# A change to a kernel

A Trainium2 kernel in raw Bass. Each change is traced through the code before it is run; then its result is given, and at the end why.

## The inputs

From the reference program:

~~~python
D_MODEL = 1024
BATCH = 1
SEQ = 512
DEPTH = 1
D_MIX = D_MODEL
D_ATTN = D_MIX // 2
D_CONV = D_MIX - D_ATTN
N_HEADS = 8
HEAD_DIM = D_ATTN // N_HEADS
CONV_WIDTH = 3
MOBA_BLOCK = 256
MOBA_TOPK = 3
Q_CHUNK = 64
ROPE_THETA = 10000.0
EPS = 1e-6
NEG = -1e30
kernel_name = "hymba_moba_shortconv_adaln_block"
_drawn_inputs = setup_inputs
def setup_inputs(seed: int = 0) -> dict:
    key = jax.random.key(seed)
    ks = jax.random.split(key, 13)
    d_in_cols = 4 * D_ATTN + 4 * D_CONV
    x = jax.random.normal(ks[0], (BATCH, SEQ, D_MODEL), jnp.float32)
    c = jax.random.normal(ks[1], (BATCH, D_MODEL), jnp.float32)
    offsets = jax.random.randint(ks[2], (BATCH, 1), 0, 1024, dtype=jnp.int32)
    positions = jnp.arange(SEQ, dtype=jnp.int32)[None, :] + offsets
    w_ada = jax.random.normal(ks[3], (D_MODEL, 3 * D_MODEL), jnp.float32) * (0.5 * D_MODEL ** -0.5)
    b_ada = 0.01 * jax.random.normal(ks[4], (3 * D_MODEL,), jnp.float32)
    g_norm = 1.0 + 0.02 * jax.random.normal(ks[5], (D_MODEL,), jnp.float32)
    w_in = jax.random.normal(ks[6], (D_MODEL, d_in_cols), jnp.float32) * D_MODEL ** -0.5
    w_conv = jax.random.normal(ks[7], (CONV_WIDTH, D_CONV), jnp.float32) * CONV_WIDTH ** -0.5
    g_attn_out = 1.0 + 0.02 * jax.random.normal(ks[8], (D_ATTN,), jnp.float32)
    g_conv_out = 1.0 + 0.02 * jax.random.normal(ks[9], (D_CONV,), jnp.float32)
    w_out = jax.random.normal(ks[10], (D_MIX, D_MODEL), jnp.float32) * D_MIX ** -0.5
    g_final = 1.0 + 0.02 * jax.random.normal(ks[11], (D_MODEL,), jnp.float32)
    return {"x": x, "c": c, "positions": positions, "w_ada": w_ada, "b_ada": b_ada,
            "g_norm": g_norm, "w_in": w_in, "w_conv": w_conv, "g_attn_out": g_attn_out,
            "g_conv_out": g_conv_out, "w_out": w_out, "g_final": g_final}
def setup_inputs(seed=0):
    import zlib
    import numpy as np
    out = dict(_drawn_inputs(seed))
    spreads = {}
    factors = {'b_ada': 6.272, 'g_norm': 7.543, 'g_attn_out': 8.0, 'g_conv_out': 8.0, 'g_final': 2.824}
    for name, (base, spread) in spreads.items():
        noise = np.random.default_rng([zlib.crc32(name.encode()), seed]).standard_normal(out[name].shape)
        drawn = base * np.exp(spread * noise) if base else spread * noise
        out[name] = __import__('jax').numpy.asarray(drawn.astype(out[name].dtype))
    for name, factor in factors.items():
        out[name] = (out[name] * factor).astype(out[name].dtype)
    return out
~~~

## The kernel

This version passes the check below. Parts that the changes do not touch are left out, as marked.

~~~python
import concourse.bass as bass
from concourse import mybir
from contextlib import ExitStack
F32 = mybir.dt.float32
F32R = mybir.dt.float32r
I32 = mybir.dt.int32
ALU = mybir.AluOpType
ACT = mybir.ActivationFunctionType
P = 128
BANK = 512
HD = 64
TAPS = 3
EPS = 1e-6
MASKED = 1e30
PI = 3.141592653589793
TWO_PI_INV = 1.0 / (2.0 * PI)
ROUND = 1.5 * 2.0 ** 23
PI_BELOW = 3.1415925
C_B, C_GN, C_GA, C_GC, C_WC, C_SIGN, C_INVF, N_PRM = 0, 24, 32, 36, 40, 52, 64, 96
UNITS = ["H0", "B0", "Q1", "K1", "ZC0", "ZA0", "C1", "H1", "B1", "ZC1", "Q2", "K2", "ZA1",
         "C2", "H2", "B2", "Q3", "K3", "ZC2", "C3", "H3", "B3", "ZC3", "ZA2", "ZA3"]
U = {name: n for n, name in enumerate(UNITS)}
NU = len(UNITS)
W_CONV0, W_ATTN0, NSLOT = NU, NU + 4, NU + 8
HEAD_W = 896
def two_pi_pieces(bits, low):
    pieces, rest, unit = [], 2.0 * PI, 2.0 ** (3 - bits)
    while unit >= low:
        piece = int(rest / unit) * unit
        if piece:
            pieces.append(piece)
        rest -= piece
        unit /= 2.0 ** bits
    return pieces
def build(nc, x, c, pos, prm_d, ada0_d, ada_d, whead_d, wslots_d, gfin_d, out):
    S, D = x.shape
    KT, TT, NP = D // P, S // P, 4
    assert S == BANK and KT == 8 and TT == 4 and D == 2 * BANK
    NADA = KT + 4
    S_AT = {3: 0, 2: 512, 0: 896, 1: 1024}
    T_AT = {0: 0, 1: 512, 3: 896, 2: 1024}
    S_ORDER = [2, 0, 3, 1]
    TRI = 1280
    SB, TB = [2 * BANK, 5 * BANK], 5 * BANK
    V_BANK = [3, 4, 5, 6]
    PIECES = [(0, 0, 512, 5), (0, 512, 1024, 6), (1, 0, 512, 7), (1, 512, 1024, 4), (2, 0, 512, 1),
              (2, 512, 1024, 0), (3, 0, 512, 2), (3, 512, 768, 3), (3, 768, 1024, 5)]
    gate_d = nc.dram_tensor("gate_row", [P, KT], F32, kind="Internal").ap()
    CONV = PIECES[:7] + [(3, 512, 1024, 3)]
    NC = len(CONV)
    with ExitStack() as ctx:
        cursor = [(nc.sbuf_base + 31) // 32 * 32]
        def at(name, offset, shape, dt=F32):
            return nc.alloc_sbuf_tensor_at(name, [P, *shape], dt, offset=offset)
        def room(size):
            offset = cursor[0]
            cursor[0] = (offset + size + 31) // 32 * 32
            return offset
        def sb(name, shape, dt=F32):
            size = 4
            for n in shape:
                size *= n
            return at(name, room(size), shape, dt)
        def sem(name):
            return ctx.enter_context(nc.semaphore(name))
# ... lines 66 to 71 left out
        w_hi = [at(f"w_hi{i}", base + 8192 * i, [D], F32R) for i in range(6)]
# ... lines 73 to 75 left out
        cos_t, sin_t = sb("cos_t", [S]), sb("sin_t", [S])
# ... lines 77 to 81 left out
        posf = at("posf", base + 4096 + 1024, [TT])
        sin_k, cos_k = at("sin_k", base + 8192, [TT, P]), at("cos_k", base + 10240, [TT, P])
# ... lines 84 to 102 left out
        ada = [at(f"ada{i}", base + 8192 * i, [2, D]) for i in range(4)]
# ... lines 104 to 113 left out
        gate = sb("gate", [D])
        mod_junk = at("mod_junk", base, [D])
        base = cursor[0]
        gfin = sb("gfin", [D])
        c_bc = at("c_bc", base, [D])
        prm = sb("prm", [N_PRM])
        posi = sb("posi", [TT], I32)
        gs, sh, b1 = sb("gs", [KT]), sb("sh", [KT]), sb("b1", [KT])
        acc = sb("acc", [KT])
        gcol = sb("gcol", [KT])
        ssx, ssx_e, rstd = sb("ssx", [TT]), sb("ssx_e", [TT]), sb("rstd", [TT])
        nhalf = sb("nhalf", [8])
        rmin, psums, prec = sb("rmin", [8]), sb("psums", [8]), sb("prec", [8])
        ssy, rsy = sb("ssy", [2, TT]), sb("rsy", [2, TT])
        ss2, fin_e, fin = sb("ss2", [16]), sb("fin_e", [TT]), sb("fin", [TT])
        assert cursor[0] <= nc.sbuf_usable_end, (cursor[0], nc.sbuf_usable_end)
        ps = ctx.enter_context(nc.psum_tensor("ps", [P, 8 * BANK], F32))
        def bank(b, lo=0, hi=BANK, p0=0, p1=P):
            return ps[p0:p1, b * BANK + lo:b * BANK + hi]
        c_in, pos_in, prm_in, gfin_in = sem("c_in"), sem("pos_in"), sem("prm_in"), sem("gfin_in")
        x_in = [sem(f"x_in{m}") for m in range(TT)]
        a0_in = [sem(f"a0_in{i}") for i in range(2)]
        ada_in = [sem(f"ada_in{i}") for i in range(4)]
        raw_in = [sem(f"raw_in{i}") for i in range(3)]
        x2_in, out_done = [sem(f"x2_in{m}") for m in range(TT)], sem("out_done")
        out_left = sem("out_left")
        pool_step, ident_ok, mask_ok, ones_ok, u0_ok = (sem("pool_step"), sem("ident_ok"), sem("mask_ok"),
                                                        sem("ones_ok"), sem("u0_ok"))
        c_silu, cb_out, cb_ok = sem("c_silu"), sem("cb_out"), sem("cb_ok")
        x_sq, x_rstd, x_norm, x_norm3, x_tr = sem("x_sq"), sem("x_rstd"), sem("x_norm"), sem("x_norm3"), sem("x_tr")
        angle, trig_k, trig_tr, trig_ok = sem("angle"), sem("trig_k"), sem("trig_tr"), sem("trig_ok")
        mod_step, mod_ok, b1_ok = sem("mod_step"), sem("mod_ok"), sem("b1_ok")
        h_ok, hhi_ok, hlo_ok = sem("h_ok"), sem("hhi_ok"), sem("hlo_ok")
        hw_hi0, hw_hi, hw_lo, chunk_done, head_out = sem("hw_hi0"), sem("hw_hi"), sem("hw_lo"), sem("chunk_done"), sem("head_out")
# ... lines 148 to 157 left out
        READ_BY = {"C": c_copy, "H": u_ok, "B": y_conv, "ZC": zc_ok, "ZA": za_ok}
# ... lines 159 to 166 left out
        def raw_place(r):
            return raw[r % 3], raw_in[r % 3], 16 * (r // 3 + 1)
        def slot_place(n):
            if n >= W_ATTN0:
                return wa_hi[:, n - W_ATTN0, :], wa_lo[:, n - W_ATTN0, :]
            i = (n + 4) % 6
            return w_hi[i][:, :], w_lo[i][:, :]
        def emptied(n):
            kind, p = UNITS[n][:-1], int(UNITS[n][-1])
            if kind in "QK":
                return rope_m, 2 * p + (2 if kind == "K" else 1)
            return READ_BY[kind], p + 1
        def ada_place(j):
            i = j % 4 if j < KT else j % 2
            before = [jj for jj in range(1, j) if (jj % 4 if jj < KT else jj % 2) == i]
            return ada[i], ada_in[i], 16 * (len(before) + 1)
        def group(g):
            return (yc_raw, yc_hi, yc_lo) if g == 0 else (ya_raw, ya_hi, ya_lo)
# ... lines 185 to 188 left out
        def _(sp):
            def load_raw(r, src, wide):
                dst, arrived, _ = raw_place(r)
                if 3 <= r < KT + 3:
                    sp.wait_ge(hw_lo, r - 2)
                elif r >= KT + 3:
                    sp.wait_ge(s_lo, r - KT - 2)
                sp.dma_start(dst[:, 0:wide], src).then_inc(arrived, 16)
            def load_ada(j):
                dst, arrived, _ = ada_place(j)
                if j >= 4:
                    sp.wait_ge(mod_step, 2 * ((j - 4 if j < 10 else j - 2) + 1))
                sp.dma_start(dst[:, :, :], ada_d[j - 1]).then_inc(arrived, 16)
            for m in range(TT):
                sp.dma_start(xt[:, m, :], x[m * P:(m + 1) * P, :]).then_inc(x_in[m], 16)
            for two in range(2):
                sp.dma_start(ada[0][:, two, :], ada0_d[two]).then_inc(a0_in[two], 16)
            for j in range(KT):
                load_raw(j, whead_d[j], HEAD_W)
                if j + 1 < KT:
                    load_ada(j + 1)
            def heads_together(dst, src, done):
                for of, to in ((0, 0), (32, 64), (64, 32), (96, 96)):
                    sp.dma_start(dst[to:to + 32, :, :].bitcast(F32), src[of:of + 32, :, :].bitcast(F32)).then_inc(done, 16)
            def regroup_q(p):
                sp.wait_ge(q_split, p + 1)
                sp.wait_ge(qk_lo, 2 * p + 1)
                sp.wait_ge(scores, 6 * p)
                heads_together(qd, qt, dup_q)
            def regroup_k(p):
                sp.wait_ge(k_split, p + 1)
                sp.wait_ge(qk_lo, 2 * p + 2)
                sp.wait_ge(scores, 6 * p)
                heads_together(kd, kt, dup_k)
            for n in range(NSLOT):
# ... lines 224 to 233 left out
                if n == NU - 1:
# ... lines 235 to 237 left out
                    sp.dma_start(gfin[:, :], gfin_d.partition_broadcast(P)).then_inc(gfin_in, 16)
            sp.wait_ge(scores, 3 * 2 * NP)
            for m in range(TT):
                sp.dma_start(x2[:, m, :], x[m * P:(m + 1) * P, :]).then_inc(x2_in[m], 16)
            for m in range(TT - 1):
                sp.wait_ge(fin_left, m + 1)
                sp.wait_ge(fin_right, m + 1)
                sp.dma_start(out[m * P:(m + 1) * P, :], x2[:, m, :]).then_inc(out_done, 16)
            m = TT - 1
            for i, lo in enumerate((BANK, BANK + 2 * P)):
                sp.wait_ge(fin_right, TT + i)
                sp.dma_start(out[m * P:(m + 1) * P, lo:lo + 2 * P], x2[:, m, lo:lo + 2 * P]).then_inc(out_done, 16)
            sp.wait_ge(out_done, 16 * (TT + 1))
            sp.wait_ge(out_left, 32)
        @block.scalar
        def _(act):
            nc.scalar.dma_start(crow[0:1, :], c).then_inc(c_in, 16)
            nc.scalar.dma_start(posi[:, :], pos).then_inc(pos_in, 16)
            nc.scalar.dma_start(prm[:, :], prm_d).then_inc(prm_in, 16)
            act.wait_ge(c_in, 16)
            nc.scalar.activation(crow[0:1, :], crow[0:1, :], ACT.Silu).then_inc(c_silu, 1)
            def square_x(m):
                act.wait_ge(x_in[m], 16)
                if m:
                    act.wait_ge(x_sq, m)
                nc.scalar.activation(x_junk[:, :], xt[:, m, :], ACT.Square, scale=D ** -0.5,
                                     accum_out=ssx[:, m:m + 1]).then_inc(x_sq, 1)
            def head_w(j):
                src, arrived, count = raw_place(j)
                act.wait_ge(arrived, count)
                if j >= 4:
                    act.wait_ge(chunk_done, j - 3)
                nc.scalar.activation(w_hi[j % 4][:, 0:HEAD_W], src[:, 0:HEAD_W], ACT.Copy).then_inc(hw_hi, 1)
            def slot(n):
                src, arrived, count = raw_place(KT + n)
                act.wait_ge(arrived, count)
                if 2 <= n < 5:
                    act.wait_ge(chunk_done, n + 3)
                elif n == 5:
                    act.wait_ge(head_out, 7)
                elif n >= W_ATTN0:
                    act.wait_ge(unit_out, NU)
                elif n >= 6:
                    act.wait_ge(unit_out, n - 5)
                nc.scalar.activation(slot_place(n)[0], src[:, :], ACT.Copy).then_inc(s_hi, 1)
            square_x(0)
            square_x(1)
            square_x(2)
            act.wait_ge(angle, angle_steps)
            for src, dst in ((ang, sin_k), (turns, cos_k)):
                nc.scalar.activation(dst[:, :, :].rearrange("p m (r f) -> p m r f", r=4),
                                     src[:, :, :].unsqueeze(2).broadcast_to([P, TT, 4, 32]), ACT.Sin).then_inc(trig_k, 1)
            square_x(3)
            act.wait_ge(trig_tr, 1)
            nc.scalar.activation(sin_t[:, :], bank(2), ACT.Copy, scale=prm[:, C_SIGN:C_SIGN + 1]).then_inc(trig_ok, 1)
            def scale_last_x(lo, hi):
                nc.scalar.activation(xt[:, TT - 1, lo:hi], xt[:, TT - 1, lo:hi], ACT.Copy, scale=rstd[:, TT - 1:TT]
                                     ).then_inc(x_norm3, 1)
            act.wait_ge(x_rstd, TT)
            scale_last_x(0, P)
            for j in range(KT):
# ... lines 299 to 305 left out
                act.wait_ge(x_tr, j + 1)
                if j >= 2:
                    act.wait_ge(hlo_ok, j - 1)
                nc.scalar.activation(h_hi[:, j], bank(0), ACT.Identity, scale=gs[:, j:j + 1],
                                     bias=sh[:, j:j + 1]).then_inc(hhi_ok, 1)
                if j == 0:
                    scale_last_x(P, D)
                    act.wait_ge(trig_tr, 2)
                    nc.scalar.activation(cos_t[:, :], bank(3), ACT.Copy).then_inc(trig_ok, 1)
                nc.scalar.activation(h32[:, j % 2], bank(0), ACT.Identity, scale=gs[:, j:j + 1],
                                     bias=sh[:, j:j + 1]).then_inc(h_ok, 1)
                if j >= KT - 2:
                    slot(j - (KT - 2))
            def q_high(p):
                act.wait_ge(rope_r, 2 * p + 1)
                act.wait_ge(dup_q, 64 * p)
                nc.scalar.activation(qt[:, 0], rq[:, :], ACT.Copy, scale=-(HD ** -0.5)).then_inc(q_split, 1)
            def k_high(p):
                act.wait_ge(rope_r, 2 * p + 2)
                act.wait_ge(dup_k, 64 * p)
                nc.scalar.activation(kt[:, 0], rk[:, :], ACT.Copy).then_inc(k_split, 1)
            def value_high(m):
                act.wait_ge(head_out, 3 + m)
                nc.scalar.activation(v2[:, m, :, 0:HD], bank(V_BANK[m]).rearrange("p (h d) -> p h d", d=HD),
                                     ACT.Copy).then_inc(v_hi, 1)
            def copy_c(p):
                if p == 0:
                    act.wait_ge(head_out, 7)
                else:
                    act.wait_ge(unit_out, U[f"C{p}"] + 1)
                    act.wait_ge(u_ok, p)
                nc.scalar.activation(cz[:, :], bank(7 if p == 0 else U[f"C{p}"] % 2), ACT.Copy).then_inc(c_copy, 1)
            def silu(name):
                n, p = U[name], int(name[2])
                to, ok, used = (zc, zc_ok, yc_gated) if name[1] == "C" else (za, za_ok, ya_gated)
                act.wait_ge(unit_out, n + 1)
                act.wait_ge(used, p)
                nc.scalar.activation(to[:, :], bank(n % 2), ACT.Silu).then_inc(ok, 1)
            def exponents(p, h):
                for n, i in enumerate(S_ORDER):
                    e = 4 * h + n
                    a, w = S_AT[i], P * (i + 1)
                    act.wait_ge(row_min, 8 * p + e + 1)
                    nc.scalar.activation(probs[h][:, a:a + w], probs[h][:, a:a + w], ACT.Exp, scale=-1.0,
                                         bias=rmin[:, e:e + 1], accum_out=psums[:, e:e + 1]).then_inc(exps, 1)
            def probs_high(p, h):
                act.wait_ge(p_tr, 2 * p + h + 1)
                act.wait_ge(pv_out, 2 * p + h)
                nc.scalar.activation(pt_hi[:, :], ps[:, TB:TB + TRI], ACT.Copy).then_inc(p_hi, 1)
            def other_half(p, h):
                act.wait_ge(pv_out, 2 * p + h + 1)
                act.wait_ge(y_attn, 2 * p)
                src = bank(2, p0=64, p1=128) if h == 0 else bank(3, p0=0, p1=64)
                nc.scalar.activation(ytmp[64 * h:64 * h + 64, :], src, ACT.Copy).then_inc(y_tmp, 1)
            def square_y(g, p):
                if g == 0:
                    act.wait_ge(y_conv, p + 1)
                    src = yc[:, :]
                else:
                    act.wait_ge(y_attn, 2 * p + 2)
                    src = ya_raw[:, p]
                if p >= 2:
                    act.wait_ge(sq_add[g], p - 1)
                nc.scalar.activation(sqsum[:, g] if p == 0 else sq[:, g], src, ACT.Square).then_inc(sq_ok[g], 1)
            def y_high(g, p):
                if g == 0:
                    act.wait_ge(yc_gated, p + 1)
                    act.wait_ge(mod_step, 2 * NADA)
                else:
                    act.wait_ge(ya_gated, p + 1)
                    act.wait_ge(pv_out, 2 * NP)
                nc.scalar.activation(group(g)[1][:, p], group(g)[0][:, p], ACT.Copy).then_inc(y_hi, 1)
# ... lines 378 to 471 left out
            def square_out(e):
                m, lo, hi, _ = PIECES[e]
                act.wait_ge(x2_ok, NC + e + 1)
                if e:
                    act.wait_ge(x2_sq, e)
                nc.scalar.activation(sq_junk[:, 0:hi - lo], x2[:, m, lo:hi], ACT.Square, scale=D ** -0.5,
                                     accum_out=ss2[:, e:e + 1]).then_inc(x2_sq, 1)
            def scale_left(m):
                act.wait_ge(fin_rs, m + 1)
                act.wait_ge(x2_g, m + 1)
                nc.scalar.activation(x2[:, m, 0:BANK], x2[:, m, 0:BANK], ACT.Copy,
                                     scale=fin[:, m:m + 1]).then_inc(fin_left, 1)
# ... lines 484 to 497 left out
        def _(pool):
            nc.gpsimd.memset(ident[:, :], 0.0).then_inc(pool_step, 1)
            nc.gpsimd.memset(mask[:, :], 0.0).then_inc(pool_step, 1)
            nc.gpsimd.memset(nhalf[:, :], -0.5).then_inc(pool_step, 1)
            pool.wait_ge(pool_step, 1)
            nc.gpsimd.affine_select(out=ident[:, :], in_=ident[:, :], compare_op=ALU.not_equal, fill=1.0, base=0,
                                    pattern=[[-1, P]], channel_multiplier=1).then_inc(ident_ok, 1)
            pool.wait_ge(pool_step, 3)
            nc.gpsimd.affine_select(out=mask[:, S - P:S], in_=mask[:, S - P:S], compare_op=ALU.is_ge, fill=MASKED,
                                    base=0, pattern=[[-1, P]], channel_multiplier=1).then_inc(mask_ok, 1)
            for m in range(TT):
                pool.wait_ge(x_sq, m + 1)
                nc.gpsimd.tensor_scalar(ssx_e[:, m:m + 1], ssx[:, m:m + 1], EPS, None, ALU.add).then_inc(pool_step, 1)
                pool.wait_ge(pool_step, 4 + m)
                nc.gpsimd.tensor_tensor(rstd[:, m:m + 1], ssx_e[:, m:m + 1], nhalf[:, 0:1], ALU.pow
                                        ).then_inc(x_rstd, 1)
            def slot(n):
                src = raw_place(KT + n)[0]
                hi, lo = slot_place(n)
                pool.wait_ge(s_hi, n + 1)
                nc.gpsimd.tensor_tensor(lo, src[:, :], hi.bitcast(F32), ALU.subtract).then_inc(s_lo, 1)
            def add_square(g, p):
                pool.wait_ge(sq_ok[g], p + 1)
                if p >= 2:
                    pool.wait_ge(sq_add[g], p - 1)
                nc.gpsimd.tensor_tensor(sqsum[:, g], sqsum[:, g], sq[:, g], ALU.add).then_inc(sq_add[g], 1)
            def y_rstd(g):
                pool.wait_ge(ssq_ok, g + 1)
                nc.gpsimd.tensor_tensor(rsy[:, g, :], ssy[:, g, :], nhalf[:, 0:TT], ALU.pow).then_inc(rs_ok, 1)
            def y_low(p):
                pool.wait_ge(y_hi, p + 1)
                nc.gpsimd.tensor_tensor(yc_lo[:, p], yc_raw[:, p], yc_hi[:, p].bitcast(F32), ALU.subtract
                                        ).then_inc(yc_low_ok, 1)
# ... lines 531 to 566 left out
            for m in range(TT):
                if m < TT - 1:
                    pool.wait_ge(x2_sq, 2 * m + 1)
                    if m == 0:
                        pool.wait_ge(gfin_in, 16)
                    nc.gpsimd.tensor_tensor(x2[:, m, 0:BANK], x2[:, m, 0:BANK], gfin[:, 0:BANK], ALU.mult
                                            ).then_inc(x2_g, 1)
                pool.wait_ge(fin_sum, m + 1)
                nc.gpsimd.tensor_tensor(fin[:, m:m + 1], fin_e[:, m:m + 1], nhalf[:, 0:1], ALU.pow
                                        ).then_inc(fin_rs, 1)
        @block.vector
        def _(dve):
            nc.vector.memset(ones[:, :], 1.0).then_inc(ones_ok, 1)
            nc.vector.memset(u[:, 0:TAPS - 1], 0.0).then_inc(u0_ok, 1)
            steps = [0]
            def step(ins):
                ins.then_inc(angle, 1)
                steps[0] += 1
                dve.wait_ge(angle, steps[0])
            dve.wait_ge(pos_in, 16)
            dve.wait_ge(prm_in, 16)
            nc.vector.scalar_tensor_tensor(out=b1[:, :], in0=prm[:, C_B + KT:C_B + 2 * KT], scalar=1.0,
                                           in1=prm[:, C_GN:C_GN + KT], op0=ALU.add, op1=ALU.mult).then_inc(b1_ok, 1)
            nc.vector.tensor_copy(posf[:, :], posi[:, :]).then_inc(b1_ok, 1)
            dve.wait_ge(b1_ok, 2)
            for m in range(TT):
                ins = nc.vector.tensor_scalar(ang[:, m, :], prm[:, C_INVF:C_INVF + 32], posf[:, m:m + 1], None, ALU.mult)
            step(ins)
            step(nc.vector.tensor_scalar(turns[:, :, :], ang[:, :, :], TWO_PI_INV, ROUND, ALU.mult, ALU.add))
            step(nc.vector.tensor_scalar(turns[:, :, :], turns[:, :, :], ROUND, None, ALU.subtract))
# ... lines 597 to 600 left out
            step(nc.vector.scalar_tensor_tensor(out=turns[:, :, :], in0=ang[:, :, :], scalar=-1.0,
                                                in1=ang[:, :, :], op0=ALU.mult, op1=ALU.min))
            nc.vector.tensor_scalar(turns[:, :, :], turns[:, :, :], PI / 2, None, ALU.add).then_inc(angle, 1)
            def mod_half(j, two):
                if j == 0:
                    src = ada[0]
                    dve.wait_ge(a0_in[two], 16)
                else:
                    src, arrived, count = ada_place(j)
                    dve.wait_ge(arrived, count)
                if j == 0:
                    dve.wait_ge(cb_out, 2)
                if j == 1 and two == 0:
                    dve.wait_ge(cb_ok, 2)
                if j or two:
                    dve.wait_ge(mod_step, 2 * j + two)
                c_rows = c_bc[:, :] if j else ps[:, 4 * BANK:6 * BANK]
                if j < KT and two == 0:
                    to, first = acc[:, j:j + 1], 0.0
                elif j < KT:
                    to, first = sh[:, j:j + 1], prm[:, C_B + j:C_B + j + 1]
                else:
                    at = 2 * (j - KT) + two
                    to, first = gcol[:, at:at + 1], prm[:, C_B + 2 * KT + at:C_B + 2 * KT + at + 1]
                dve.tensor_tensor_reduce(mod_junk[:, :], src[:, two, :], c_rows, 1.0, first, ALU.mult, ALU.add,
                                         to).then_inc(mod_step, 1)
            def scale_x(m):
                dve.wait_ge(x_rstd, m + 1)
                nc.vector.tensor_scalar(xt[:, m, :], xt[:, m, :], rstd[:, m:m + 1], None, ALU.mult).then_inc(x_norm, 1)
            scale_x(0)
            scale_x(1)
            scale_x(2)
            mod_half(0, 0)
            mod_half(0, 1)
            src, arrived, count = raw_place(0)
            dve.wait_ge(arrived, count)
            nc.vector.tensor_copy(w_hi[0][:, 0:HEAD_W], src[:, 0:HEAD_W]).then_inc(hw_hi0, 1)
            for i in range(2):
                nc.vector.tensor_copy(c_bc[:, i * BANK:(i + 1) * BANK], bank(4 + i)).then_inc(cb_ok, 1)
            for j in range(KT):
                if j:
                    for two in range(2):
                        mod_half(j, two)
                dve.wait_ge(hw_hi if j else hw_hi0, j if j else 1)
                nc.vector.tensor_tensor(w_lo[j % 4][:, 0:HEAD_W], raw_place(j)[0][:, 0:HEAD_W],
                                        w_hi[j % 4][:, 0:HEAD_W].bitcast(F32), ALU.subtract).then_inc(hw_lo, 1)
                dve.wait_ge(hhi_ok, j + 1)
                dve.wait_ge(h_ok, j + 1)
                nc.vector.tensor_tensor(h_lo[:, j], h32[:, j % 2], h_hi[:, j].bitcast(F32), ALU.subtract
                                        ).then_inc(hlo_ok, 1)
            def rope(name):
                p, k = int(name[1]), name[0] == "K"
                count = 2 * p + k
                if p == 0:
                    b = 1 + k
                    dve.wait_ge(head_out, 1 + k)
                    dve.wait_ge(trig_ok, 2)
                else:
                    b = U[name] % 2
                    dve.wait_ge(unit_out, U[name] + 1)
                if k:
                    dve.wait_ge(rope_r, count)
                    dve.wait_ge(k_split, p)
                else:
# ... lines 665 to 671 left out
            def q_low(p):
                dve.wait_ge(q_split, p + 1)
                dve.wait_ge(rope_r, 2 * p + 1)
                dve.wait_ge(dup_q, 64 * p)
                nc.vector.scalar_tensor_tensor(out=qt[:, 1], in0=rq[:, :], scalar=-(HD ** -0.5),
                                               in1=qt[:, 0].bitcast(F32), op0=ALU.mult, op1=ALU.subtract
                                               ).then_inc(qk_lo, 1)
            def k_low(p):
                dve.wait_ge(k_split, p + 1)
                dve.wait_ge(rope_r, 2 * p + 2)
                dve.wait_ge(dup_k, 64 * p)
                nc.vector.tensor_tensor(kt[:, 1], rk[:, :], kt[:, 0].bitcast(F32), ALU.subtract).then_inc(qk_lo, 1)
            def value_low(m):
                dve.wait_ge(v_hi, m + 1)
                nc.vector.tensor_tensor(v2[:, m, :, HD:P], bank(V_BANK[m]).rearrange("p (h d) -> p h d", d=HD),
                                        v2[:, m, :, 0:HD].bitcast(F32), ALU.subtract).then_inc(v_lo, 1)
# ... lines 688 to 705 left out
            def conv_out(p):
                dve.wait_ge(tap_ok, 3 * p + 3)
                dve.wait_ge(unit_out, U[f"B{p}"] + 1)
                nc.vector.tensor_tensor(yc[:, :], yc[:, :], bank(U[f"B{p}"] % 2), ALU.mult).then_inc(y_conv, 1)
            def conv_gated(p):
                dve.wait_ge(zc_ok, p + 1)
                dve.wait_ge(y_conv, p + 1)
                nc.vector.scalar_tensor_tensor(out=yc_raw[:, p], in0=yc[:, :], scalar=prm[:, C_GC + p:C_GC + p + 1],
                                               in1=zc[:, :], op0=ALU.mult, op1=ALU.mult).then_inc(yc_gated, 1)
            def least(p, h):
                if p == 0 and h == 0:
                    dve.wait_ge(mask_ok, 1)
                if p:
                    dve.wait_ge(p_tr, 2 * (p - 1) + h + 1)
                for n, i in enumerate(S_ORDER):
                    if n != 1:
                        dve.wait_ge(scores, 6 * p + 2 * max(n, 1) + h - 1)
                    a, w = S_AT[i], P * (i + 1)
                    e = 4 * h + n
                    dve.tensor_tensor_reduce(probs[h][:, a:a + w], mask[:, S - w:S], ps[:, SB[h] + a:SB[h] + a + w], 1.0,
                                             3.0e38, ALU.add, ALU.min, rmin[:, e:e + 1]).then_inc(row_min, 1)
            def normalise(p, h):
                dve.wait_ge(exps, 8 * p + 4 * h + 4)
                nc.vector.reciprocal(prec[:, 4 * h:4 * h + 4], psums[:, 4 * h:4 * h + 4]).then_inc(rec_ok, 1)
                dve.wait_ge(rec_ok, 2 * p + h + 1)
                for n, i in enumerate(S_ORDER):
                    a, w = S_AT[i], P * (i + 1)
                    e = 4 * h + n
                    ins = nc.vector.tensor_scalar(probs[h][:, a:a + w], probs[h][:, a:a + w], prec[:, e:e + 1], None,
                                                  ALU.mult)
                ins.then_inc(p_norm, 1)
            def probs_low(p, h):
                dve.wait_ge(p_hi, 2 * p + h + 1)
                nc.vector.tensor_tensor(pt_lo[:, :], ps[:, TB:TB + TRI], pt_hi[:, :].bitcast(F32), ALU.subtract
                                        ).then_inc(p_lo, 1)
            def join_halves(p, h):
                dve.wait_ge(y_tmp, 2 * p + h + 1)
                a, b = 64 * h, 64 * h + 64
                nc.vector.tensor_tensor(ya_raw[a:b, p], ytmp[a:b, :], bank(2 + h, p0=a, p1=b), ALU.add).then_inc(y_attn, 1)
            def attn_gated(p):
                dve.wait_ge(za_ok, p + 1)
                dve.wait_ge(sq_ok[1], p + 1)
                dve.wait_ge(y_attn, 2 * p + 2)
                nc.vector.scalar_tensor_tensor(out=ya_raw[:, p], in0=ya_raw[:, p], scalar=prm[:, C_GA + p:C_GA + p + 1],
                                               in1=za[:, :], op0=ALU.mult, op1=ALU.mult).then_inc(ya_gated, 1)
            def y_sums(g):
                dve.wait_ge(ssq_out, g + 1)
                b = (4, 3)[g]
                nc.vector.tensor_scalar(ssy[:, g, :], bank(b, 0, TT), 1.0 / (NP * P), EPS, ALU.mult, ALU.add
                                        ).then_inc(ssq_ok, 1)
# ... lines 756 to 831 left out
            def y_low(p):
                dve.wait_ge(y_hi, NP + p + 1)
                nc.vector.tensor_tensor(ya_lo[:, p], ya_raw[:, p], ya_hi[:, p].bitcast(F32), ALU.subtract
                                        ).then_inc(ya_low_ok, 1)
# ... lines 836 to 862 left out
            def sum_out(m):
                e = 2 * m
                dve.wait_ge(x2_sq, e + 2)
                nc.vector.tensor_scalar(fin_e[:, m:m + 1], ss2[:, e:e + 1], ss2[:, e + 1:e + 2], EPS,
                                        ALU.add, ALU.add).then_inc(fin_sum, 1)
            def scale_right(m):
                dve.wait_ge(fin_rs, m + 1)
                if m == 0:
                    dve.wait_ge(gfin_in, 16)
                nc.vector.scalar_tensor_tensor(out=x2[:, m, BANK:], in0=x2[:, m, BANK:], scalar=fin[:, m:m + 1],
                                               in1=gfin[:, BANK:], op0=ALU.mult, op1=ALU.mult).then_inc(fin_right, 1)
# ... lines 874 to 896 left out
        def _(pe):
            def mm3(o, a_hi, a_lo, b_hi, b_lo, start, stop):
                nc.tensor.matmul(o, a_hi, b_lo, start=start, stop=False)
                nc.tensor.matmul(o, a_lo, b_hi, start=False, stop=False)
                return nc.tensor.matmul(o, a_hi, b_hi, start=False, stop=stop)
            pe.wait_ge(ones_ok, 1)
            pe.wait_ge(c_silu, 1)
            for i in range(2):
                nc.tensor.matmul(bank(4 + i), ones[0:1, :], crow[0:1, i * BANK:(i + 1) * BANK], start=True, stop=True
                                 ).then_inc(cb_out, 1)
            pe.wait_ge(ident_ok, 1)
            pe.wait_ge(mask_ok, 1)
            def keep_warm(w):
                nc.tensor.matmul(bank(7, 0, w), ident[:, :], mask[:, 0:w], start=True, stop=True)
            keep_warm(BANK)
            for n, (b, src) in enumerate(((2, sin_k), (3, cos_k))):
                pe.wait_ge(trig_k, n + 1)
                for m in range(TT):
                    ins = nc.tensor.transpose(bank(b, m * P, (m + 1) * P), src[:, m, :], ident[:, :])
                ins.then_inc(trig_tr, 1)
            def x_tile(j):
                if j:
                    pe.wait_ge(h_ok, j)
                for m in range(TT):
                    if j == 0:
                        if m < TT - 1:
                            pe.wait_ge(x_norm, m + 1)
                        else:
                            pe.wait_ge(x_norm3, 1)
                    if j == 1 and m == TT - 1:
                        pe.wait_ge(x_norm3, 2)
                    ins = nc.tensor.transpose(bank(0, m * P, (m + 1) * P), xt[:, m, j * P:(j + 1) * P], ident[:, :])
                ins.then_inc(x_tr, 1)
            def head_operands(j):
                i = j % 4
                for b, col in ((1, 0), (2, P)):
                    cols = slice(col, col + P)
                    yield bank(b), w_hi[i][:, cols], w_lo[i][:, cols], h_hi[:, j], h_lo[:, j], True
                for m in range(TT):
                    t = slice(m * P, (m + 1) * P)
                    yield (bank(V_BANK[m]), h_hi[:, j, t], h_lo[:, j, t], w_hi[i][:, 2 * P:2 * P + BANK],
                           w_lo[i][:, 2 * P:2 * P + BANK], False)
                cols = slice(HEAD_W - P, HEAD_W)
                yield bank(7), w_hi[i][:, cols], w_lo[i][:, cols], h_hi[:, j], h_lo[:, j], True
            def head_chunk(j):
                pe.wait_ge(hw_hi if j else hw_hi0, j if j else 1)
                pe.wait_ge(hhi_ok, j + 1)
                operands = list(head_operands(j))
                for n in (0, 5, 6, 3, 4, 1, 2):
                    o, a_hi, _, b_hi, _, _ = operands[n]
                    if j == 0 and n in (3, 4):
                        pe.wait_ge(cb_ok, n - 2)
                    if j == 0 and n in (1, 2):
                        pe.wait_ge(trig_ok, n)
                    nc.tensor.matmul(o, a_hi, b_hi, start=(j == 0), stop=False)
                if j + 1 < KT:
                    x_tile(j + 1)
                pe.wait_ge(hw_lo, j + 1)
                if j == KT - 1:
                    pe.wait_ge(hlo_ok, j + 1)
                    for o, a_hi, a_lo, b_hi, b_lo, _ in head_operands(j):
                        nc.tensor.matmul(o, a_hi, b_lo, start=False, stop=False)
                        ins = nc.tensor.matmul(o, a_lo, b_hi, start=False, stop=True)
                        ins.then_inc(head_out, 1)
                    return
                for o, a_hi, a_lo, b_hi, b_lo, channel_rows in head_operands(j):
                    if channel_rows:
                        nc.tensor.matmul(o, a_lo, b_hi, start=False, stop=False)
                    else:
                        nc.tensor.matmul(o, a_hi, b_lo, start=False, stop=False)
                pe.wait_ge(hlo_ok, j + 1)
                for o, a_hi, a_lo, b_hi, b_lo, channel_rows in head_operands(j):
                    if channel_rows:
                        ins = nc.tensor.matmul(o, a_hi, b_lo, start=False, stop=False)
                    else:
                        ins = nc.tensor.matmul(o, a_lo, b_hi, start=False, stop=False)
                ins.then_inc(chunk_done, 1)
            x_tile(0)
            keep_warm(2 * P)
            for j in range(KT):
                head_chunk(j)
            def unit(name):
                n = U[name]
                hi, lo = slot_place(n)
                pe.wait_ge(s_lo, n + 1)
                if n == 0:
                    pe.wait_ge(h_ok, KT)
                elif n == 1:
                    pe.wait_ge(rope_m, 1)
                else:
                    pe.wait_ge(*emptied(n - 2))
                for k in range(KT):
                    cols = slice(k * P, (k + 1) * P)
                    ins = mm3(bank(n % 2), hi[:, cols], lo[:, cols], h_hi[:, k], h_lo[:, k], k == 0, k == KT - 1)
                ins.then_inc(unit_out, 1)
            def score(p):
                pe.wait_ge(dup_q, 64 * p + 64)
# ... lines 994 to 1011 left out
            def transpose_probs(p, h):
                pe.wait_ge(p_norm, 2 * p + h + 1)
                if h == 0:
                    pe.wait_ge(row_min, 8 * p + 8)
                for i in range(TT):
                    for j in range(i + 1):
                        a = S_AT[i] + j * P
                        o = TB + T_AT[j] + (i - j) * P
                        ins = nc.tensor.transpose(ps[:, o:o + P], probs[h][:, a:a + P], ident[:, :])
                ins.then_inc(p_tr, 1)
            def values(p, h):
                pe.wait_ge(p_hi, 2 * p + h + 1)
                pe.wait_ge(row_min, 8 * p + 8)
                for n, pt in enumerate((pt_hi, pt_lo)):
                    if n:
                        pe.wait_ge(p_lo, 2 * p + h + 1)
                    for j in range(TT):
                        ins = nc.tensor.matmul(bank(2 + h, j * P, BANK), v2[:, j, 2 * p + h, :],
                                               pt[:, T_AT[j]:T_AT[j] + S - j * P],
                                               start=(j == 0 and n == 0), stop=(j == TT - 1 and n == 1))
                ins.then_inc(pv_out, 1)
            def y_squares(g):
                b = (4, 3)[g]
                pe.wait_ge(sq_add[g], NP - 1)
                pe.wait_ge(y_attn, 2 * NP)
                for m in range(TT):
                    t = slice(m * P, (m + 1) * P)
                    ins = nc.tensor.matmul(bank(b, m, m + 1), sqsum[:, g, t], ones[:, 0:1], start=True, stop=True)
                ins.then_inc(ssq_out, 1)
# ... lines 1041 to 1121 left out
_INS = ["x", "c", "positions", "w_ada", "b_ada", "g_norm", "w_in", "w_conv", "g_attn_out", "g_conv_out",
        "w_out", "g_final"]
def host_layout(v):
    import numpy as np
    D, A = 1024, 512
    w_in, w_ada = v["w_in"], v["w_ada"]
    start = {"Q": 0, "K": A, "V": 2 * A, "ZA": 3 * A, "B": 4 * A, "C": 5 * A, "H": 6 * A, "ZC": 7 * A}
    def cols(name):
        kind, p = name[:-1], int(name[-1])
        n = np.arange(P)
        if kind in "QK":
            n = (n // 32 % 2) * 64 + (n // 64) * 32 + n % 32
        return start[kind] + p * P + n
    def columns(a):
        return np.ascontiguousarray(a.reshape(-1, P).T)
    ada = np.empty((12, P, 2, D), np.float32)
    for j in range(12):
        for two in range(2):
# ... lines 1140 to 1143 left out
    whead = np.ascontiguousarray(w_in[:, head].reshape(8, P, HEAD_W))
    slots = [w_in[:, cols(name)].reshape(8, P, P).transpose(1, 0, 2).reshape(P, D) for name in UNITS]
    slots += [v["w_out"][A + p * P:A + (p + 1) * P] for p in range(4)]
    slots += [v["w_out"][p * P:(p + 1) * P] for p in range(4)]
    prm = np.zeros((P, N_PRM), np.float32)
# ... lines 1149 to 1151 left out
    prm[:, C_GA:C_GA + 4] = columns(v["g_attn_out"])
    prm[:, C_GC:C_GC + 4] = columns(v["g_conv_out"])
    prm[:, C_WC:C_WC + 12] = columns(v["w_conv"])
    i = np.arange(P)
    prm[:, C_SIGN] = np.where(i < 64, 1.0, -1.0)
    prm[:, C_INVF:C_INVF + 32] = (10000.0 ** (-np.arange(32) / 32)).astype(np.float32)
    return [("x", v["x"][0]), ("c", v["c"]), ("pos", np.ascontiguousarray(v["positions"].reshape(4, P).T)),
            ("prm", prm), ("ada0", np.ascontiguousarray(ada[0].transpose(1, 0, 2))), ("ada", ada[1:]), ("whead", whead), ("wslots", np.ascontiguousarray(np.stack(slots))),
            ("gfin", v["g_final"])]
def kernel(**inputs):
    import numpy as np
    import concourse.bacc as bacc
    from concourse.bass_utils import run_bass_kernel_spmd as run
    nc = bacc.Bacc("TRN2", target_bir_lowering=False, num_devices=1, dynamic_dma_scratch_size=64)
    arrays, args = {}, []
    given = host_layout({name: np.ascontiguousarray(inputs[name]) for name in _INS})
    for name, a in given:
        a = np.ascontiguousarray(a)
        arrays[f"in_{name}"] = a
        args.append(nc.dram_tensor(f"in_{name}", a.shape, mybir.dt.from_np(a.dtype), kind="ExternalInput").ap())
    args.append(nc.dram_tensor("out_0", inputs["x"].shape[1:], F32, kind="ExternalOutput").ap())
    build(nc, *args)
    r = run(nc, [arrays], core_ids=[0])
    return r.results[0]["out_0"].reshape(inputs["x"].shape)
~~~

## The check

Each version is built for the chip and then run in the instruction-level simulator with its race detector on. The run must end, and the outputs must be finite and agree with the reference within bounds. A version can fail by a data race, a semaphore race, a deadlock, NaN or inf, wrong values, a read of memory that it has not written, or a refusal by the build. The simulator fills memory that was never written with NaN and refuses most reads of bytes that still belong to an earlier tile. The race detector takes semaphore waits and drains, with what follows from them, as order. Queue order serves between TensorE's matmuls and transposes, except in the row-tile case below; on another engine it does not order a compute instruction's write after an earlier compute instruction's read, whatever the distance. It also counts as data races, when nothing orders them, two engines on one PSUM bank and 32-partition quadrant, reads included; two matmuls from different row tiles of one tiling mode into one bank and quadrant; and two Pool instructions in which different Q7 cores both read or both write the same 16 partitions, the cores being counted from each operand's start partition. A wait on an engine's compute instruction covers its earlier compute instructions. Most reads of SBUF or PSUM bytes last written under another tensor's name are refused, padding included.

## Change 1, to the kernel above

~~~diff
--- before.py
+++ after.py
@@ -16,7 +16,7 @@
 TWO_PI_INV = 1.0 / (2.0 * PI)
 ROUND = 1.5 * 2.0 ** 23
 PI_BELOW = 3.1415925
-C_B, C_GN, C_GA, C_GC, C_WC, C_SIGN, C_INVF, N_PRM = 0, 24, 32, 36, 40, 52, 64, 96
+C_B, C_GN, C_GA, C_GC, C_WC, C_SIGN, C_INVF, C_POS, N_PRM = 0, 24, 32, 36, 40, 52, 64, 96, 100
 UNITS = ["H0", "B0", "Q1", "K1", "ZC0", "ZA0", "C1", "H1", "B1", "ZC1", "Q2", "K2", "ZA1",
          "C2", "H2", "B2", "Q3", "K3", "ZC2", "C3", "H3", "B3", "ZC3", "ZA2", "ZA3"]
 U = {name: n for n, name in enumerate(UNITS)}
@@ -32,7 +32,7 @@
         rest -= piece
         unit /= 2.0 ** bits
     return pieces
-def build(nc, x, c, pos, prm_d, ada0_d, ada_d, whead_d, wslots_d, gfin_d, out):
+def build(nc, x, c, prm_d, ada0_d, ada_d, whead_d, wslots_d, gfin_d, out):
     S, D = x.shape
     KT, TT, NP = D // P, S // P, 4
     assert S == BANK and KT == 8 and TT == 4 and D == 2 * BANK
@@ -117,7 +117,6 @@
         gfin = sb("gfin", [D])
         c_bc = at("c_bc", base, [D])
         prm = sb("prm", [N_PRM])
-        posi = sb("posi", [TT], I32)
         gs, sh, b1 = sb("gs", [KT]), sb("sh", [KT]), sb("b1", [KT])
         acc = sb("acc", [KT])
         gcol = sb("gcol", [KT])
@@ -130,7 +129,7 @@
         ps = ctx.enter_context(nc.psum_tensor("ps", [P, 8 * BANK], F32))
         def bank(b, lo=0, hi=BANK, p0=0, p1=P):
             return ps[p0:p1, b * BANK + lo:b * BANK + hi]
-        c_in, pos_in, prm_in, gfin_in = sem("c_in"), sem("pos_in"), sem("prm_in"), sem("gfin_in")
+        c_in, prm_in, gfin_in = sem("c_in"), sem("prm_in"), sem("gfin_in")
         x_in = [sem(f"x_in{m}") for m in range(TT)]
         a0_in = [sem(f"a0_in{i}") for i in range(2)]
         ada_in = [sem(f"ada_in{i}") for i in range(4)]
@@ -199,6 +198,7 @@
                 if j >= 4:
                     sp.wait_ge(mod_step, 2 * ((j - 4 if j < 10 else j - 2) + 1))
                 sp.dma_start(dst[:, :, :], ada_d[j - 1]).then_inc(arrived, 16)
+            sp.dma_start(prm[:, :], prm_d).then_inc(prm_in, 16)
             for m in range(TT):
                 sp.dma_start(xt[:, m, :], x[m * P:(m + 1) * P, :]).then_inc(x_in[m], 16)
             for two in range(2):
@@ -252,8 +252,6 @@
         @block.scalar
         def _(act):
             nc.scalar.dma_start(crow[0:1, :], c).then_inc(c_in, 16)
-            nc.scalar.dma_start(posi[:, :], pos).then_inc(pos_in, 16)
-            nc.scalar.dma_start(prm[:, :], prm_d).then_inc(prm_in, 16)
             act.wait_ge(c_in, 16)
             nc.scalar.activation(crow[0:1, :], crow[0:1, :], ACT.Silu).then_inc(c_silu, 1)
             def square_x(m):
@@ -283,13 +281,14 @@
             square_x(0)
             square_x(1)
             square_x(2)
+            act.wait_ge(cb_out, 2)
+            for i in range(2):
+                nc.scalar.activation(c_bc[:, i * BANK:(i + 1) * BANK], bank(4 + i), ACT.Copy).then_inc(cb_ok, 1)
+            square_x(3)
             act.wait_ge(angle, angle_steps)
             for src, dst in ((ang, sin_k), (turns, cos_k)):
                 nc.scalar.activation(dst[:, :, :].rearrange("p m (r f) -> p m r f", r=4),
                                      src[:, :, :].unsqueeze(2).broadcast_to([P, TT, 4, 32]), ACT.Sin).then_inc(trig_k, 1)
-            square_x(3)
-            act.wait_ge(trig_tr, 1)
-            nc.scalar.activation(sin_t[:, :], bank(2), ACT.Copy, scale=prm[:, C_SIGN:C_SIGN + 1]).then_inc(trig_ok, 1)
             def scale_last_x(lo, hi):
                 nc.scalar.activation(xt[:, TT - 1, lo:hi], xt[:, TT - 1, lo:hi], ACT.Copy, scale=rstd[:, TT - 1:TT]
                                      ).then_inc(x_norm3, 1)
@@ -309,11 +308,14 @@
                 nc.scalar.activation(h_hi[:, j], bank(0), ACT.Identity, scale=gs[:, j:j + 1],
                                      bias=sh[:, j:j + 1]).then_inc(hhi_ok, 1)
                 if j == 0:
-                    scale_last_x(P, D)
+                    act.wait_ge(trig_tr, 1)
+                    nc.scalar.activation(sin_t[:, :], bank(2), ACT.Copy, scale=prm[:, C_SIGN:C_SIGN + 1]).then_inc(trig_ok, 1)
                     act.wait_ge(trig_tr, 2)
                     nc.scalar.activation(cos_t[:, :], bank(3), ACT.Copy).then_inc(trig_ok, 1)
                 nc.scalar.activation(h32[:, j % 2], bank(0), ACT.Identity, scale=gs[:, j:j + 1],
                                      bias=sh[:, j:j + 1]).then_inc(h_ok, 1)
+                if j == 0:
+                    scale_last_x(P, D)
                 if j >= KT - 2:
                     slot(j - (KT - 2))
             def q_high(p):
@@ -511,6 +513,9 @@
                 pool.wait_ge(pool_step, 4 + m)
                 nc.gpsimd.tensor_tensor(rstd[:, m:m + 1], ssx_e[:, m:m + 1], nhalf[:, 0:1], ALU.pow
                                         ).then_inc(x_rstd, 1)
+            src, arrived, count = raw_place(0)
+            pool.wait_ge(arrived, count)
+            nc.gpsimd.tensor_copy(w_hi[0][:, 0:HEAD_W], src[:, 0:HEAD_W]).then_inc(hw_hi0, 1)
             def slot(n):
                 src = raw_place(KT + n)[0]
                 hi, lo = slot_place(n)
@@ -583,11 +588,10 @@
                 ins.then_inc(angle, 1)
                 steps[0] += 1
                 dve.wait_ge(angle, steps[0])
-            dve.wait_ge(pos_in, 16)
             dve.wait_ge(prm_in, 16)
             nc.vector.scalar_tensor_tensor(out=b1[:, :], in0=prm[:, C_B + KT:C_B + 2 * KT], scalar=1.0,
                                            in1=prm[:, C_GN:C_GN + KT], op0=ALU.add, op1=ALU.mult).then_inc(b1_ok, 1)
-            nc.vector.tensor_copy(posf[:, :], posi[:, :]).then_inc(b1_ok, 1)
+            nc.vector.tensor_copy(posf[:, :], prm[:, C_POS:C_POS + TT].bitcast(I32)).then_inc(b1_ok, 1)
             dve.wait_ge(b1_ok, 2)
             for m in range(TT):
                 ins = nc.vector.tensor_scalar(ang[:, m, :], prm[:, C_INVF:C_INVF + 32], posf[:, m:m + 1], None, ALU.mult)
@@ -605,16 +609,12 @@
                 if j == 0:
                     src = ada[0]
                     dve.wait_ge(a0_in[two], 16)
+                    dve.wait_ge(cb_ok, 2)
                 else:
                     src, arrived, count = ada_place(j)
                     dve.wait_ge(arrived, count)
-                if j == 0:
-                    dve.wait_ge(cb_out, 2)
-                if j == 1 and two == 0:
-                    dve.wait_ge(cb_ok, 2)
                 if j or two:
                     dve.wait_ge(mod_step, 2 * j + two)
-                c_rows = c_bc[:, :] if j else ps[:, 4 * BANK:6 * BANK]
                 if j < KT and two == 0:
                     to, first = acc[:, j:j + 1], 0.0
                 elif j < KT:
@@ -622,7 +622,7 @@
                 else:
                     at = 2 * (j - KT) + two
                     to, first = gcol[:, at:at + 1], prm[:, C_B + 2 * KT + at:C_B + 2 * KT + at + 1]
-                dve.tensor_tensor_reduce(mod_junk[:, :], src[:, two, :], c_rows, 1.0, first, ALU.mult, ALU.add,
+                dve.tensor_tensor_reduce(mod_junk[:, :], src[:, two, :], c_bc[:, :], 1.0, first, ALU.mult, ALU.add,
                                          to).then_inc(mod_step, 1)
             def scale_x(m):
                 dve.wait_ge(x_rstd, m + 1)
@@ -632,18 +632,16 @@
             scale_x(2)
             mod_half(0, 0)
             mod_half(0, 1)
-            src, arrived, count = raw_place(0)
-            dve.wait_ge(arrived, count)
-            nc.vector.tensor_copy(w_hi[0][:, 0:HEAD_W], src[:, 0:HEAD_W]).then_inc(hw_hi0, 1)
-            for i in range(2):
-                nc.vector.tensor_copy(c_bc[:, i * BANK:(i + 1) * BANK], bank(4 + i)).then_inc(cb_ok, 1)
             for j in range(KT):
-                if j:
+                if j >= 2:
                     for two in range(2):
                         mod_half(j, two)
                 dve.wait_ge(hw_hi if j else hw_hi0, j if j else 1)
                 nc.vector.tensor_tensor(w_lo[j % 4][:, 0:HEAD_W], raw_place(j)[0][:, 0:HEAD_W],
                                         w_hi[j % 4][:, 0:HEAD_W].bitcast(F32), ALU.subtract).then_inc(hw_lo, 1)
+                if j == 0:
+                    for two in range(2):
+                        mod_half(1, two)
                 dve.wait_ge(hhi_ok, j + 1)
                 dve.wait_ge(h_ok, j + 1)
                 nc.vector.tensor_tensor(h_lo[:, j], h32[:, j % 2], h_hi[:, j].bitcast(F32), ALU.subtract
@@ -909,7 +907,8 @@
             def keep_warm(w):
                 nc.tensor.matmul(bank(7, 0, w), ident[:, :], mask[:, 0:w], start=True, stop=True)
             keep_warm(BANK)
-            for n, (b, src) in enumerate(((2, sin_k), (3, cos_k))):
+            def table(n):
+                b, src = ((2, sin_k), (3, cos_k))[n]
                 pe.wait_ge(trig_k, n + 1)
                 for m in range(TT):
                     ins = nc.tensor.transpose(bank(b, m * P, (m + 1) * P), src[:, m, :], ident[:, :])
@@ -922,6 +921,8 @@
                         if m < TT - 1:
                             pe.wait_ge(x_norm, m + 1)
                         else:
+                            keep_warm(2 * P)
+                            table(0)
                             pe.wait_ge(x_norm3, 1)
                     if j == 1 and m == TT - 1:
                         pe.wait_ge(x_norm3, 2)
@@ -949,7 +950,7 @@
                     if j == 0 and n in (1, 2):
                         pe.wait_ge(trig_ok, n)
                     nc.tensor.matmul(o, a_hi, b_hi, start=(j == 0), stop=False)
-                if j + 1 < KT:
+                if 0 < j < KT - 1:
                     x_tile(j + 1)
                 pe.wait_ge(hw_lo, j + 1)
                 if j == KT - 1:
@@ -964,6 +965,8 @@
                         nc.tensor.matmul(o, a_lo, b_hi, start=False, stop=False)
                     else:
                         nc.tensor.matmul(o, a_hi, b_lo, start=False, stop=False)
+                if j == 0:
+                    x_tile(1)
                 pe.wait_ge(hlo_ok, j + 1)
                 for o, a_hi, a_lo, b_hi, b_lo, channel_rows in head_operands(j):
                     if channel_rows:
@@ -972,7 +975,7 @@
                         ins = nc.tensor.matmul(o, a_lo, b_hi, start=False, stop=False)
                 ins.then_inc(chunk_done, 1)
             x_tile(0)
-            keep_warm(2 * P)
+            table(1)
             for j in range(KT):
                 head_chunk(j)
             def unit(name):
@@ -1155,8 +1158,9 @@
     i = np.arange(P)
     prm[:, C_SIGN] = np.where(i < 64, 1.0, -1.0)
     prm[:, C_INVF:C_INVF + 32] = (10000.0 ** (-np.arange(32) / 32)).astype(np.float32)
-    return [("x", v["x"][0]), ("c", v["c"]), ("pos", np.ascontiguousarray(v["positions"].reshape(4, P).T)),
-            ("prm", prm), ("ada0", np.ascontiguousarray(ada[0].transpose(1, 0, 2))), ("ada", ada[1:]), ("whead", whead), ("wslots", np.ascontiguousarray(np.stack(slots))),
+    prm[:, C_POS:] = np.ascontiguousarray(v["positions"].reshape(4, P).T).view(np.float32)
+    return [("x", v["x"][0]), ("c", v["c"]), ("prm", prm), ("ada0", ada[0].transpose(1, 0, 2)),
+            ("ada", ada[1:]), ("whead", whead), ("wslots", np.ascontiguousarray(np.stack(slots))),
             ("gfin", v["g_final"])]
 def kernel(**inputs):
     import numpy as np
~~~

### Trace

1. The hunks in order.
- Constants: `C_POS` = 96, `N_PRM` 96 to 100.
- `build` loses `pos`; `posi` and `pos_in` go.
- SP: the `prm` load moves here, on `prm_in`.
- ACT: the `posi` and `prm` loads go.
- ACT: copies banks 4, 5 into `c_bc` after `cb_out` >= 2, incrementing `cb_ok`; `square_x(3)` moves before the Sins.
- ACT, j == 0: the `sin_t` copy (bank 2) moves after `h_hi[:, 0]`; `scale_last_x(P, D)` after `h32`.
- Pool: takes the copy `raw[0]` to `w_hi[0]`, on `hw_hi0`.
- DVE: `posf` from `prm[:, 96:100].bitcast(I32)`.
- DVE `mod_half`: always reads `c_bc`; j == 0 waits `cb_ok` >= 2.
- DVE: two copies go; `mod_half(1, *)` moves into j == 0, after `w_lo[0]`.
- PE: `table(n)`; `keep_warm(2 * P)` and `table(0)` enter `x_tile(0)` at m = 3; `table(1)` follows `x_tile(0)`.
- PE: `x_tile(1)` moves behind `hw_lo` >= 1 and the first low pass.
- Host: positions as raw bits in `prm[:, 96:]`.

2. Are the position bits legal and right? `positions.reshape(4, P).T` is [128, 4] int32; `.view(np.float32)` matches `prm[:, 96:100]`, and a float32 to float32 assignment keeps the bits. Values stay below 1536: subnormals, never NaN patterns. DVE reads them as I32 under the name `prm`, after `dve.wait_ge(prm_in, 16)`. Space: `prm` grows from 384 to 416 padded bytes, `posi` frees 32; net 0. `kernel` applies `np.ascontiguousarray(a)` to `ada0`. The argument order x, c, prm, ada0 fits `build`.

3. Is ACT's read of `prm[:, C_SIGN]` still ordered? DVE waits `prm_in`, then steps `angle`; ACT waits `angle_steps` before the Sins, which precede the `sin_t` copy. That chain covers it.

4. Banks 4 and 5. PE writes them and increments `cb_out` per matmul; ACT waits 2, then copies. DVE no longer reads them in `mod_half(0, *)`. PE overwrites them at j = 0: operand n = 3 is `V_BANK[1]` = 4 with `cb_ok` >= 1, n = 4 is bank 5 with `cb_ok` >= 2. ACT's increments come in the order bank 4, bank 5, so the counts keep their meaning. An ACT Copy from PSUM into F32 SBUF is legal. `c_bc` shares bytes with `gfin`, loaded at n == NU - 1 under guards in lines 235 to 237, left out. DVE reads `c_bc` after `cb_ok` >= 2 in `mod_half(0, 0)`, and every later call sits behind that wait in DVE's stream.

5. Can the start deadlock? ACT: squares 0 to 2, `cb_out` (PE needs only `ones_ok`, `c_silu`), square 3, Sins (`angle` needs only `prm_in`), `x_rstd` >= 4 (Pool needs `x_sq` >= 4, now earlier), `scale_last_x(0, P)`. PE `x_tile(0)`: m = 0..2 need `x_norm`, from DVE before `mod_half`; `table(0)` needs `trig_k` >= 1; `x_norm3` >= 1 follows; `x_tr` = 1. `table(1)` needs `trig_k` >= 2, giving `trig_tr` = 2. ACT's j = 0 then gives `hhi_ok` 1, `trig_ok` 1, 2, `h_ok` 1, `x_norm3` 2. No cycle in these lines.

6. Does the later `x_tile(1)` close a cycle? PE reaches it after `hw_lo` >= 1. DVE's `w_lo[0]` needs `hw_hi0`, from Pool, which needs only `raw_in[0]` >= 16. `x_tile(1)` needs `h_ok` >= 1 and `x_norm3` >= 2, both from step 5. `mod_half(1, *)` needs `ada_in[1]` >= 16; SP issues `load_ada(1)` unguarded after `load_raw(0)`. `mod_step` still counts j = 0, 1, 2 in order: the waits 2, 3 for j = 1 and 4, 5 for j = 2 hold. `x_tile(j + 1)` runs for j = 1..6 as before, so tiles 0..7 each run once. Lines 299 to 305, at the head of ACT's loop, are left out.

7. Banks 0, 2, 3, 7. `table(0)` writes bank 2 while `x_tile(0)` fills bank 0, both on PE. ACT reads bank 2 after `trig_tr` >= 1, bank 3 after >= 2. PE overwrites bank 2 (n = 1) after `trig_ok` >= 1 and bank 3 (n = 2) after >= 2; `sin_t` increments first. Bank 0 is rewritten by `x_tile(1)` after `h_ok` >= 1, which covers both ACT reads. `keep_warm` touches only bank 7, before chunk 0's `start=True`. All closed by these waits.

8. `scale_last_x(P, D)` rewrites `xt[:, 3, 128:1024]`, which `square_x(3)` read; `act.wait_ge(x_rstd, TT)` follows from `x_sq` >= 4 through Pool. PE reads those columns from j = 1 after `x_norm3` >= 2.

9. The Pool copy: its neighbours and its waits. `pool.wait_ge(arrived, count)` carries over `raw_in[0]` >= 16. Both operands are SBUF from partition 0, so each Q7 core keeps its own 16 partitions. DVE, PE wait `hw_hi0`; the refill of `raw[0]` (r = 3) waits `hw_lo` >= 1, behind `hw_hi0`; `head_w(4)` waits `chunk_done` >= 1. Is an F32R output legal on Pool? `slot` already writes `lo` there by `tensor_tensor`, but for `tensor_copy` the Trainium skill does not say; this stays open.

10. What did the old position in DVE's stream order before the write to `w_hi[0]`? The DVE copy stood behind the `angle` chain, `scale_x(0..2)` and both `mod_half(0, *)`. It was therefore ordered after every DVE access to `posf`, `ang`, `turns`, and after `c_silu` (via `cb_out`). It was not tied to `trig_k` or `trig_tr` by a printed wait: DVE never waits on them before that point. On Pool the write is ordered after `x_sq` >= 4 only. In the new ACT order that covers `c_silu`, `cb_out` = 2 and the `c_bc` copies, but comes before `act.wait_ge(angle, angle_steps)`. So nothing orders the Pool write after DVE's angle work or ACT's Sin reads.

11. Does `w_hi[0]` share bytes with those? `w_hi[i]` sits at `base + 8192 * i`, 4096 bytes long, and the copy covers 896 × 4 = 3584 bytes. `posf` is at `base + 5120`, `sin_k` at `base + 8192`, `cos_k` at `base + 10240`. If the two bases were equal, `sin_k` would lie on `w_hi[1]`, `posf` outside every `w_hi`, and the offsets below 5120 would be left for `crow`, `ang`, `turns` ([4, 32] F32, 512 bytes each). `posf` at 4096 + 1024 fits two 512-byte tensors from 4096 upward, and `crow` is 4096 bytes. That leaves `crow` as the likely occupant of the first 4096 bytes, and its last reader, the PE matmul pair, is covered by `cb_out` >= 2 before `square_x(3)`. The placements are in lines left out. An overlap with `ang` or `turns` is unlikely on printed evidence: the old DVE copy had no wait on ACT's Sin reads of them either, which the check would have refused. An overlap with `xt` is excluded likewise, as PE reads `xt` until j = 7. `posf` (16 bytes) could depend on the old order; `x_junk`'s last write is `square_x(3)`, covered by `x_sq` >= 4.

12. Weighing. No printed line shows an unordered access, a changed count or a cycle. The riskiest new access is Pool's write to `w_hi[0]`: `pool.wait_ge(arrived, count)` orders its read, `pool.wait_ge(x_sq, m + 1)` at m = 3 orders it after earlier users of likely aliases, and `hw_hi0` orders its readers. The open points are the F32R output of a Pool copy and unprinted aliases. The forecast is a pass.

Verdict before the run: it passes the check (chance of passing: 66 in 100).

### Result

The version passed the check. It also gave the right result on a Trainium2 chip.

## Why change 1 passed

A near version failed with a data race:

~~~text
PsumBankConflict: PSUM bank conflict (core 0): DVE READ(ps) and the earlier Activation READ(ps) both use PSUM bank 4, partitions 0-31, and nothing orders them: the earlier instruction is Activation instruction #9 and engine DVE is only synchronized with Activation instructions through #5.
Prior Instruction I-348 : ACT Activation wait:S[cb_out]>=2 out=[dt.float32@c_bc_119_set:[[1024, 128], [1, 512]]] in=[dt.float32@ps_set+2048:[[4096, 128], [1, 512]], 0, 1, 0] func=ActivationFunctionType.Copy  update:S[cb_ok]++1
[cut]
~~~

From that version to this one (the hunks that bear on the fault; 4 others are left out):

~~~diff
--- before.py
+++ after.py
@@ -282,12 +282,12 @@
             square_x(1)
             square_x(2)
+            act.wait_ge(cb_out, 2)
+            for i in range(2):
+                nc.scalar.activation(c_bc[:, i * BANK:(i + 1) * BANK], bank(4 + i), ACT.Copy).then_inc(cb_ok, 1)
+            square_x(3)
             act.wait_ge(angle, angle_steps)
             for src, dst in ((ang, sin_k), (turns, cos_k)):
                 nc.scalar.activation(dst[:, :, :].rearrange("p m (r f) -> p m r f", r=4),
                                      src[:, :, :].unsqueeze(2).broadcast_to([P, TT, 4, 32]), ACT.Sin).then_inc(trig_k, 1)
-            square_x(3)
-            act.wait_ge(cb_out, 2)
-            for i in range(2):
-                nc.scalar.activation(c_bc[:, i * BANK:(i + 1) * BANK], bank(4 + i), ACT.Copy).then_inc(cb_ok, 1)
             def scale_last_x(lo, hi):
                 nc.scalar.activation(xt[:, TT - 1, lo:hi], xt[:, TT - 1, lo:hi], ACT.Copy, scale=rstd[:, TT - 1:TT]
@@ -608,14 +610,10 @@
                     src = ada[0]
                     dve.wait_ge(a0_in[two], 16)
+                    dve.wait_ge(cb_ok, 2)
                 else:
                     src, arrived, count = ada_place(j)
                     dve.wait_ge(arrived, count)
-                if j == 0:
-                    dve.wait_ge(cb_out, 2)
-                if j == 1 and two == 0:
-                    dve.wait_ge(cb_ok, 2)
                 if j or two:
                     dve.wait_ge(mod_step, 2 * j + two)
-                c_rows = c_bc[:, :] if j else ps[:, 4 * BANK:6 * BANK]
                 if j < KT and two == 0:
                     to, first = acc[:, j:j + 1], 0.0
@@ -625,5 +623,5 @@
                     at = 2 * (j - KT) + two
                     to, first = gcol[:, at:at + 1], prm[:, C_B + 2 * KT + at:C_B + 2 * KT + at + 1]
-                dve.tensor_tensor_reduce(mod_junk[:, :], src[:, two, :], c_rows, 1.0, first, ALU.mult, ALU.add,
+                dve.tensor_tensor_reduce(mod_junk[:, :], src[:, two, :], c_bc[:, :], 1.0, first, ALU.mult, ALU.add,
                                          to).then_inc(mod_step, 1)
             def scale_x(m):
~~~

The change moves the evacuation of banks 4 and 5 into `c_bc` from DVE to ACT. In the earlier kernel, until chunk 0 overwrites them, DVE alone read those banks, in `mod_half(0, *)` through `ps[:, 4 * BANK:6 * BANK]` and in its own copies, so no second engine read them.

The near version gave ACT the copies but left `c_rows = c_bc[:, :] if j else ps[:, 4 * BANK:6 * BANK]`. Both engines waited only on `cb_out` >= 2, which orders each after PE and not after the other. The message shows this: DVE's read of bank 4 against I-348, Activation instruction #9, with DVE synchronized only through #5.

The rule stands in the check and in the Trainium skill, "PSUM — Partial Sum Buffer": two engines on one bank and quadrant at once collide, reads included, and colliding readers mostly get wrong data.

This version removes the pair. `tensor_tensor_reduce` always takes `c_bc[:, :]`, so DVE no longer reads those banks here, and `dve.wait_ge(cb_ok, 2)` at j == 0 orders that SBUF read after both ACT copies. PE's overwrites remain behind `pe.wait_ge(cb_ok, n - 2)`: 1 for bank 4, 2 for bank 5. ACT's copies wait only on `cb_out` and on what the squares before them need, so neither `cb_ok` wait closes a cycle.

The trace in hindsight. The forecast was right. Step 4 decided it: DVE stops reading banks 4 and 5 and reads `c_bc` after `cb_ok` >= 2; step 12 ranked the Pool copy as riskier. Step 9's "`slot` already writes `lo` there" is unproven as support for an F32R output: the type of `w_lo` is not printed, only `w_hi` is shown as F32R. Step 11's placement of `crow`, `ang` and `turns` was a guess about left-out lines; steps 4 and 6 also leaned on left-out guards. Step 6 is false in that Pool "needs only `raw_in[0]` >= 16" for `hw_hi0`: the copy also stands behind Pool's waits up to `x_sq` >= 4, as step 10 says; ACT reaches `square_x(3)` before the Sins, so this closes no cycle. The pass settles both open doubts: the build accepts Pool's F32R `tensor_copy`, the chip run gave the right result, and the detector found no unordered alias of `w_hi[0]`.

To carry over. When a PSUM evacuation moves to another engine, list every remaining reader of that bank and quadrant: reads by two engines that wait only on the same matmul semaphore are not ordered against each other, so order one after the other, for example by a wait, or let it read the SBUF copy after its completion count.
